# A change to a kernel

A Trainium2 kernel in raw Bass. Each change is traced through the code before it is run; then its result is given, and at the end why.

## The inputs

From the reference program:

~~~python
D_MODEL = 1024
BATCH = 1
SEQ = 256
DEPTH = 2
CHUNK = 64
N_A_LAYERS = DEPTH // 2
N_B_LAYERS = DEPTH - N_A_LAYERS
MIX_WIDTH = D_MODEL
MEM_TOKENS = 256
MEM_HEADS = 4
MEM_WIDTH = D_MODEL // 4
MEM_HEAD_DIM = MEM_WIDTH // MEM_HEADS
A_WIDTH = MIX_WIDTH - MEM_WIDTH
A_HEADS = 4
A_HEAD_DIM = A_WIDTH // A_HEADS
A_CONV = 4
B_HEAD_DIM = 64
B_HEADS = A_WIDTH // B_HEAD_DIM
B_WIDTH = B_HEADS * B_HEAD_DIM
BAND_CHUNKS = 9
BAND = BAND_CHUNKS * CHUNK
KV_PAD = BAND - CHUNK
MAX_REL = 128
REL_SIZE = MAX_REL + CHUNK
D_FF = ((8 * D_MODEL // 3 + 127) // 128) * 128
FFN_CONV = 3
A_IN = 4 * A_WIDTH + 2 * A_HEADS + MEM_WIDTH
B_IN = B_WIDTH + MEM_WIDTH
EPS = 1e-6
D_FF_2 = 2816
N_NORMS = 6
HEAD_DIM = 64
CONV_CH = 512
CONV_K = 31
SWA_HQ = 8
SWA_HKV = 2
SWA_G = SWA_HQ // SWA_HKV
WINDOW = 128
BLK = 128
FOX_H = 16
AB_IN = 2 * CONV_CH + SWA_HQ * HEAD_DIM + 2 * SWA_HKV * HEAD_DIM
AB_OUT = CONV_CH + SWA_HQ * HEAD_DIM
FOX_IN = 3 * FOX_H * HEAD_DIM + FOX_H
NEG = -1e30
def setup_inputs(seed=0):
    out = dict(first_inputs(seed))
    for name, value in second_inputs(seed + 1).items():
        if name != "x":
            out[name + "_2"] = value
    return out
def setup_inputs(seed=0):
    import zlib
    import numpy as np
    out = dict(_drawn_inputs(seed))
    spreads = {}
    factors = {'a_conv_b': 5.126, 'ffn_conv_b': 3.146, 'conv_ln_b_2': 3.628}
    for name, (base, spread) in spreads.items():
        noise = np.random.default_rng([zlib.crc32(name.encode()), seed]).standard_normal(out[name].shape)
        drawn = base * np.exp(spread * noise) if base else spread * noise
        out[name] = __import__('jax').numpy.asarray(drawn.astype(out[name].dtype))
    for name, factor in factors.items():
        out[name] = (out[name] * factor).astype(out[name].dtype)
    return out
~~~

## The kernel

This version passes the check below. Parts that the changes do not touch are left out, as marked.

~~~python
from contextlib import ExitStack
import concourse.bass as bass
from concourse import mybir
F32 = mybir.dt.float32
F32R = mybir.dt.float32r
BF16 = mybir.dt.bfloat16
ALU = mybir.AluOpType
ACT = mybir.ActivationFunctionType
AXX = mybir.AxisListType.X
P = 128
D = 1024
NCH = D // P
SEQ = 256
NTB = SEQ // P
HALF = 512
# ... lines 16 to 20 left out
STEPS = DFF // FW
LAST = STEPS - 1
# ... lines 23 to 34 left out
CONV_K = 31
# ... lines 36 to 38 left out
XW = 4 * (QUADS - 1) + SEQ
# ... lines 40 to 44 left out
NARROW = 264
GROUPS = {"M0": (0, 4, 512), "M1": (4, 4, 512), "GQ": (8, 2, NARROW), "VO0": (10, 4, 512), "VO1": (22, 4, 512),
# ... lines 47 to 81 left out
OUT = {"a": (34, [6, 7, 0, 1, 2, 3, 4, 5], 2), "band": (128, [6, 7, 0, 1, 2, 3, 4, 5], 4),
       "swa": (282, [4, 5, 6, 7, 0, 1, 2, 3], 4), "fox": (446, [0, 1, 2, 3, 4, 5, 6, 7], 4)}
EVENTS = ["a", 0, "band", 1, 2, "swa", 3, 4, "fox", 5]
EV = {name: n for n, name in enumerate(EVENTS)}
POST = 4
FINAL = EV[1]
FREED = {}
def count_releases():
    n = 0
    for name in ORDER:
        a, ns, _ = GROUPS[name]
# ... lines 93 to 108 left out
    for e, name in enumerate(EVENTS):
        slots = [OUT[name][0] + i for i in range(NCH)] if name in OUT else \
# ... lines 111 to 114 left out
        FREED[slots[-1]] = ("acc", 4 * e + 4)
# ... lines 116 to 122 left out
C_MIX, C_FFN, C_KV, C_FINAL, C_ACW, C_ACB, C_AHG = 0, 16, 32, 40, 48, 96, 108
C_NG2, C_LNG, C_LNB = 128, 224, 228
C_FCW = [256, 384]
C_FCB = [256 + 66, 384 + 66]
C_CW, C_CB = 512, 636
NORMS = {"a": (1, 1, 0, C_MIX), 0: (2, 2, 1, C_FFN), "kv": (3, 3, 2, C_KV), "band": (3, 4, 2, C_MIX + 8), "kv2": (3, 5, 2, C_KV),
         1: (4, 6, 3, C_FFN + 8), 2: (5, 7, 5, C_NG2), "swa": (6, 8, 6, C_NG2 + 16), 3: (7, 9, 7, C_NG2 + 32),
         4: (8, 10, 8, C_NG2 + 48), "fox": (9, 11, 9, C_NG2 + 64), 5: (10, 12, 10, C_NG2 + 80)}
N_FINAL = 4
def a_head_rows(h):
    at, left, out = h * A_DH, A_DH, []
    while left:
        n = min(left, P - at % P)
        out.append((at // P, at % P, n))
        at, left = at + n, left - n
    return out
# ... lines 139 to 146 left out
def width(kind):
    return 512 if kind.startswith("mem") else CAUSAL
def cuts(kind):
    return [(0, 256), (256, 512)] if kind.startswith("mem") else [(0, P), (P, CAUSAL)]
def build(nc, x, mem, norm_mix_g, norm_ffn_g, a_w_in, a_gate_b, a_conv_w, a_conv_b, a_head_g, a_w_out,
          kv_norm_g, w_kv, b_w_in, b_rel_bias, b_w_out, mem_w_kv, ffn_w_up, ffn_conv_w, ffn_conv_b,
# ... lines 153 to 156 left out
    with ctx:
        def sb(name, shape, dt=F32):
            return ctx.enter_context(nc.sbuf_tensor(name, shape, dt))
        def sem(name):
            return ctx.enter_context(nc.semaphore(name))
# ... lines 162 to 165 left out
        x_tok = sb("x_tok", [P, NTB, D])
        act_parts = sb("act_parts", [P, 2, NCH, SEQ], F32R)
# ... lines 168 to 185 left out
        ident = sb("ident", [P, P])
# ... lines 187 to 240 left out
        mem_tok = qk[:, 0:8, :].rearrange("p (b c) t -> p b (c t)", b=NTB)
# ... lines 242 to 263 left out
        vtok = vals[:, :].rearrange("p (b f) -> p b f", b=NTB)
        gate_t = [p_sb[:, b, 0:FW] for b in range(NTB)]
        hid_t = [p_sb[:, b, FW:2 * FW] for b in range(NTB)]
        gu_t = [p_sb[:, b, 0:2 * FW] for b in range(NTB)]
        gate_cv = [p_sb[:, b, 512:768].rearrange("p (k t) -> p k t", k=2) for b in range(NTB)]
        gate_f = [p_sb[:, b, 768:1024].rearrange("p (k t) -> p k t", k=2) for b in range(NTB)]
        hid_f = [pt_sb[:, b, 0:FW].rearrange("p (k t) -> p k t", k=2) for b in range(NTB)]
        conv_gate = [cv[:, 2 + b, :] for b in range(NTB)]
        def act_part(part, c, b):
            return act_parts[:, part, c, b * P:(b + 1) * P]
        gate_all = pt_sb[:, 0, 512:1024].rearrange("p (k t) -> p k t", k=2)
        gate_cv_all = pt_sb[:, 1, 512:1024].rearrange("p (k t) -> p k t", k=2)
        gate_act = p_sb[:, 0, 0:512].rearrange("p (k t) -> p k t", k=2)
        hid_all = p_sb[:, 0, 512:1024].rearrange("p (k t) -> p k t", k=2)
        half_sb = [p_sb[:, 1, part * HALF:(part + 1) * HALF].rearrange("p (k t) -> p k t", k=2) for part in range(2)]
        rstd2 = rstd[:, :].rearrange("p (a t) -> p a t", a=1).to_broadcast([P, 2, SEQ])
# ... lines 280 to 283 left out
        def out_whole(kind, c, part):
# ... lines 285 to 288 left out
            if kind.startswith("mem"):
# ... lines 290 to 292 left out
            return act_parts[:, part, c, :]
        def slot_size(t):
            return 4 * NARROW if t in NARROW_SLOTS else 2 * HALF
        two = [ctx.enter_context(nc.psum_tensor(f"two{j}", [P, 1024], F32)) for j in range(4)]
        bank = [two[j // 2][:, j % 2 * 512:(j % 2 + 1) * 512] for j in range(8)]
        acc = [[bank[0], bank[1]], [bank[2], bank[3]]]
# ... lines 299 to 304 left out
        pj, tb, st = bank[4:6], bank[6:8], bank[3]
# ... lines 306 to 308 left out
        place, before = {}, {}
# ... lines 310 to 315 left out
        hi_done = sem("hi_done")
        lo_done = sem("lo_done")
        w_tm = sem("w_tm")
        w_dn = sem("w_dn")
        pj_full = [sem(f"pj_full{b}") for b in range(NTB)]
# ... lines 321 to 324 left out
        xt_full = sem("xt_full")
        ah = sem("ah")
        al = sem("al")
# ... lines 328 to 352 left out
        ff_hi = [sem(f"ff_hi{b}") for b in range(NTB)]
        ff_lo = [sem(f"ff_lo{b}") for b in range(NTB)]
        ff_cp = [sem(f"ff_cp{b}") for b in range(NTB)]
        ff_cv = [sem(f"ff_cv{b}") for b in range(NTB)]
# ... lines 357 to 363 stand in the diff
        vec_const = sem("vec_const")
        par_ps = sem("par_ps")
        par_ready = sem("par_ready")
        qk_tap = sem("qk_tap")
# ... lines 368 to 430 left out
        def cols(c0, c=0, n=1):
            return par[:, c0 + c:c0 + c + n]
        @block.sync
        def _(sp):
            def slot_free(t):
                if t < RING:
                    return
                kind, n = FREED[t - RING]
# ... lines 439 to 448 stand in the diff
            def out_rows(phase, w):
                first, order, _ = OUT[phase]
                for i, c in enumerate(order):
                    slot_free(first + i)
                    sp.dma_start(raw[:, (first + i) % RING, 0:D], w[c * P:(c + 1) * P, :]).then_inc(landed[(first + i) % RING], 16)
            def ffn(f, w_gate, g0, w_up, u0, w_down, between=None):
                gv, uv = by_rows(w_gate), by_rows(w_up)
                for i in range(4):
                    t = FFN_AT[f] + i
                    slot_free(t)
                    dst = raw[:, t % RING, 0:2 * HALF].rearrange("p (k n) -> p k n", k=2)
                    sp.dma_start(dst[:, :, 0:FW], gv[:, 2 * i:2 * i + 2, g0:g0 + FW]).then_inc(landed[t % RING], 16)
                    sp.dma_start(dst[:, :, FW:2 * FW], uv[:, 2 * i:2 * i + 2, u0:u0 + FW]).then_inc(landed[t % RING], 16)
                for s in range(STEPS + 1):
                    if between and s in between:
                        between[s]()
                    if 1 <= s < STEPS:
                        for part, (v, n0) in enumerate(((gv, g0), (uv, u0))):
                            for i in range(2):
                                t = gate_slots(f, s) + 2 * part + i
                                slot_free(t)
                                sp.dma_start(raw[:, t % RING, 0:2 * HALF].rearrange("p (k n) -> p k n", k=4),
                                             v[:, 4 * i:4 * i + 4, n0 + s * FW:n0 + (s + 1) * FW]).then_inc(landed[t % RING], 16)
                    for sd in {LAST - 1: [], LAST: [LAST - 2, LAST - 1]}.get(s, [s - 1] if s else []):
                        for k in range(2):
                            t = down_slots(f, sd) + k
# ... lines 475 to 483 stand in the diff
            group("GQ", a_w_in[0], 4 * A_WIDTH)
            group("VO0", a_w_in[0], 2 * A_WIDTH)
            def part_rows(name, w, n0):
                for i in range(2):
                    t = PART_AT[name] + i
                    slot_free(t)
                    sp.dma_start(raw[:, t % RING, 0:2 * HALF].rearrange("p (k n) -> p k n", k=4),
                                 by_rows(w)[:, 4 * i:4 * i + 4, n0:n0 + SEQ]).then_inc(landed[t % RING], 16)
# ... lines 492 to 495 left out
            group("VO1", a_w_in[0], 2 * A_WIDTH + HALF)
            for name in ("AQ2", "AK2"):
                a_part_rows(name)
            sp.wait_ge(tabr_ready, 1)
            sp.dma_start(tab_dram, tabr).then_inc(tab_out, 16)
            group("VO2", a_w_in[0], 2 * A_WIDTH + 2 * HALF)
            out_rows("a", a_w_out[0])
            def spread_table(h):
                sp.wait_ge(tab_out, 16)
                sp.dma_start(bass.AP(tensor=tab_rows.tensor, offset=h * P * CAUSAL, ap=[[P * CAUSAL, 4], [CAUSAL, P], [1, CAUSAL]]),
                             bass.AP(tensor=tab_dram.tensor, offset=h * 512, ap=[[512, 4], [0, P], [1, CAUSAL]])).then_inc(tab_wide, 16)
            def load_relb(h):
                sp.wait_ge(acc_full, 4 * EV["a"] + 4)
                sp.wait_ge(tab_wide, 48)
# ... lines 510 to 527 left out
            for j in range(2):
                for i in range(4):
# ... lines 530 to 532 left out
                    for part in range(2):
                        n0 = HALF * (1 - part) + j * SEQ
                        sp.dma_start(dst[:, :, part * SEQ:(part + 1) * SEQ],
                                     gu[:, 2 * i:2 * i + 2, n0:n0 + SEQ]).then_inc(landed[t % RING], 16)
            def swap_keys():
                for b in range(NTB):
                    sp.wait_ge(t_free[b], TI["ABK"] + 1)
                sp.dma_start(kswap[0:64, :], qk[64:128, 4, :]).then_inc(kswap_in, 16)
                sp.dma_start(kswap[64:128, :], qk[0:64, 4, :]).then_inc(kswap_in, 16)
# ... lines 542 to 552 left out
            for b in range(NTB):
                for half in range(2):
                    sp.wait_ge(x_upd, 4 * EV[5] + 2 * b + half + 1)
                    sp.dma_start(out[0, b * P:(b + 1) * P, half * HALF:(half + 1) * HALF],
                                 x_tok[:, b, half * HALF:(half + 1) * HALF]).then_inc(stored, 16)
            sp.wait_ge(stored, 16 * 4)
        @block.gpsimd
        def _(pool):
            nc.gpsimd.memset(eps[:, 0:1], EPS)
            nc.gpsimd.memset(eps[:, 1:2], 4 * EPS)
            nc.gpsimd.memset(ident[:, :], 0.0).then_inc(ident_ready, 1)
# ... lines 564 to 647 left out
        def _(act):
            split = [0]
            def splits(upto):
                while split[0] <= min(upto, SLOTS - 1):
                    t = split[0]
                    act.wait_ge(landed[t % RING], LANDED[t])
                    n = slot_size(t)
                    nc.scalar.copy(w_hi[:, t % RING, 0:n], raw[:, t % RING, 0:n]).then_inc(hi_done, 1)
                    split[0] += 1
            def fetch_table(function):
                nc.scalar.activation(fetch[:, :], eps[:, 0:1], function)
            def moment_x(ni, b):
# ... lines 660 to 665 left out
                nc.scalar.activation(junk[:, :], x_tok[:, b, :], ACT.Square, accum_out=ssx[:, b:b + 1]).then_inc(sq_x, 1)
                act.wait_ge(sq_x, 2 * ni + b + 1)
                nc.scalar.activation(ssx[:, b:b + 1], ssx[:, b:b + 1], ACT.Sqrt, bias=eps[:, 0:1], scale=1.0 / D).then_inc(std_x, 1)
            def moment_h0(e, b):
                p, scale = e - POST, (1.0 if EVENTS[e] in OUT else 4.0) / D
# ... lines 671 to 673 left out
                nc.scalar.activation(junk[:, 0:HALF], acc[b][0], ACT.Square, scale=gain, accum_out=ssh[:, b, 0:1]).then_inc(sq_h, 1)
                act.wait_ge(sq_h, 4 * p + 2 * b + 1)
                nc.scalar.activation(msh[:, b:b + 1], ssh[:, b, 0:1], ACT.Identity, bias=bias, scale=scale).then_inc(sum_h, 1)
            def moment_h1(e, b):
                p, scale = e - POST, (1.0 if EVENTS[e] in OUT else 4.0) / D
                gain = 1.0 if EVENTS[e] in OUT else rx[:, b:b + 1]
                act.wait_ge(acc_full, 4 * e + 2 * b + 2)
                nc.scalar.activation(junk[:, HALF:D], acc[b][1], ACT.Square, scale=gain, accum_out=ssh[:, b, 1:2]).then_inc(sq_h, 1)
                act.wait_ge(sq_h, 4 * p + 2 * b + 2)
                act.wait_ge(sum_h, 2 * p + b + 1)
                nc.scalar.activation(msh[:, b:b + 1], ssh[:, b, 1:2], ACT.Sqrt, bias=msh[:, b:b + 1], scale=scale).then_inc(std_h, 1)
# ... lines 685 to 692 stand in the diff
                                             scale=cols(col, c)).then_inc(ah, 1)
            def arrive(e, key, table):
                first = OUT[EVENTS[e]][0] + NCH if EVENTS[e] in OUT else FFN_AT[EVENTS[e]] + 6 * STEPS
                ni = NORMS[key][2]
                fetch_table(ACT.Sqrt)
                def second_block():
                    if e >= POST:
                        moment_h1(e, 1)
# ... lines 701 to 716 left out
            def rx_ready(key, b):
                act.wait_ge(rx_done, 2 * NORMS[key][2] + b + 1)
            def whole(name, b):
                act.wait_ge(pj_full[b], GI[name] + 1)
            def ffn(f, conv):
                first = FFN_AT[f]
                def silu(b):
                    whole(("ffn", f), b)
                    rx_ready(f, b)
                    nc.scalar.activation(gate_t[b], pj[b][:, 0:FW], ACT.Silu, scale=rx[:, b:b + 1]).then_inc(ff_ga[b], 1)
                def hid_hi(b):
                    act.wait_ge(t_full[b], TI[("ffn", f)] + 1)
                    nc.scalar.copy(hid_part(0, b, 0), tb[b][:, 0:2 * P].rearrange("p (k t) -> p k t", k=2)).then_inc(ff_hi[b], 1)
                def take(b):
# ... lines 731 to 733 left out
                    nc.scalar.copy(gu_t[b][:, FW:2 * FW], pj[b][:, FW:2 * FW]).then_inc(pj_free[b], 1)
                def conv_hid(b):
# ... lines 736 to 743 left out
                    nc.scalar.copy(hid_part(0, b, 0), hid_f[b]).then_inc(ff_hi[b], 1)
# ... lines 745 to 751 left out
                def second_half(part, f, s):
# ... lines 753 to 755 left out
                    nc.scalar.copy(half_sb[part], wide_half(part, 1)).then_inc(ff_half[part], 1)
                for s in range(1, STEPS):
# ... lines 758 to 782 left out
                    if s == LAST:
                        act.wait_ge(w_dn, FREED[down_slots(f, LAST - 2) + 1][1])
                    nc.scalar.copy(hid_whole(s, 0), hid_all).then_inc(ff_hid_hi, 1)
# ... lines 786 to 792 left out
            def turned(name, dst, b, n):
                act.wait_ge(t_full[b], TI[name] + 1)
                nc.scalar.copy(dst, tb[b][:, 0:n * P].rearrange("p (k t) -> p k t", k=n)).then_inc(t_free[b], 1)
# ... lines 796 to 812 left out
            def pt_copy(phase, n):
# ... lines 814 to 818 left out
                nc.scalar.copy(pt_sb[:, g % 2, :].rearrange("p (a n) -> p a n", a=2)[:, :, 0:w],
                               place[g][:, :].rearrange("p (a n) -> p a n", a=2)[:, :, 0:w]).then_inc(h_ptc, 1)
            def o_hi(phase, n):
                g, (kind, _, c) = PAIR0[phase] + n, PAIRS[phase][n]
                act.wait_ge(h_o, g + 1)
                nc.scalar.copy(out_whole(kind, c, 0), place[g][:, 0:SEQ]).then_inc(h_ohi, 1)
            def attention(phase, between=None):
                last = len(PAIRS[phase])
                for n in range(last + 2):
# ... lines 828 to 833 left out
                    if between:
                        between(n)
            def log_sigmoid(n, k):
                act.wait_ge(gates_z, n)
                nc.scalar.activation(lf_sb[:, :, 0:k], za_sb[:, :, 0:k], ACT.Exp, scale=-1.0).then_inc(gates_e, 1)
                act.wait_ge(gates_e, 2 * n - 1)
# ... lines 840 to 851 stand in the diff
            splits(5)
            turned("M0", mk[:, 0, :, 0:P], 0, 2)
            splits(7)
            turned("M0", mk[:, 0, :, P:SEQ], 1, 2)
# ... lines 856 to 863 left out
            def take_vo(j, b):
                name = f"VO{j}"
                whole(name, b)
                if j == 0:
                    nc.scalar.activation(vaug[:, b, 0:2, 0:A_DH], pj[b][:, 0:2 * A_DH].rearrange("p (h e) -> p h e", h=2), ACT.Copy,
                                         scale=rx[:, b:b + 1])
                    ins = nc.scalar.activation(vaug[:, b, 2, 0:P], pj[b][:, 2 * A_DH:HALF], ACT.Copy, scale=rx[:, b:b + 1])
                elif j == 1:
                    nc.scalar.activation(vaug[:, b, 2, P:A_DH], pj[b][:, 0:A_DH - P], ACT.Copy, scale=rx[:, b:b + 1])
# ... lines 873 to 877 left out
            def last_tap(name):
                act.wait_ge(fp_taken, PI[name] + 1)
                for m in range(2):
                    c = a_chunk(name) + m
                    ins = nc.scalar.activation(qk[:, c, :], raw_qk[:, m, :], ACT.Identity, bias=cols(C_ACB, c),
                                               scale=cols(C_ACW + 3 * 12, c))
# ... lines 884 to 908 left out
            nc.scalar.activation(emm[:, :, :], emm[:, :, :], ACT.Exp, scale=-1.0).then_inc(gates_em, 1)
# ... lines 910 to 945 left out
            def head_squares(stage):
# ... lines 947 to 955 left out
                nc.scalar.activation(small[:, 1, 4 * stage:4 * stage + 4], small[:, 0, 4 * stage:4 * stage + 4], ACT.Sqrt,
                                     bias=eps[:, 0:1], scale=1.0 / A_DH).then_inc(ml_std, 1)
            def heads_hi(stage):
                for b in range(NTB):
                    act.wait_ge(ml_t, 2 * stage + b + 1)
                    for c in range(3 * stage, 3 * stage + 3):
                        nc.scalar.activation(act_part(0, c, b), hm_turned(b, c), ACT.Copy, scale=cols(C_AHG, c)).then_inc(ml_yhi, 1)
# ... lines 963 to 975 left out
            def hi_chunk(key, c, b):
                nc.scalar.activation(act_part(0, c, b), acc[b][c // 4][:, c % 4 * P:(c % 4 + 1) * P], ACT.Copy,
                                     scale=cols(NORMS[key][3], c)).then_inc(ah, 1)
            def band_hi(b):
                if b == 0:
                    whole("VA", 0)
                for c in range(NCH):
                    if b and c % 4 == 0:
                        act.wait_ge(al, 16 * NORMS["kv"][1] + 8 * b + c + 4)
                    if b and c % 2 == 0:
                        act.wait_ge(w_tm, FREED[108 + c // 2][1]) if c < 6 else whole("VA", 1)
                    hi_chunk("band", c, b)
            def keys_hi(half):
                act.wait_ge(fp_full, PI["Q2"] + 1) if half else act.wait_ge(w_tm, FREED[PART_AT["Q2"]][1])
# ... lines 990 to 1046 left out
            def take_gate(j, b):
                whole(f"GU{j}", b)
                rx_ready("swa", b)
                nc.scalar.activation(conv_gate[b], pj[b][:, 0:SEQ], ACT.Sigmoid,
                                     scale=rx[:, b:b + 1]).then_inc(cv_gate[b], 1)
            def copy_stacked(c, i):
                act.wait_ge(x_full, 4 * c + 2 * i + 1)
                nc.scalar.copy(stacked(c, 2 * i), bank[2][:, 0:XW]).then_inc(x_act, 1)
# ... lines 1055 to 1057 left out
            def conv_out(c):
                act.wait_ge(cv_pe, c + 1)
                nc.scalar.activation(cv[:, c, :], bank[4 + c][:, 0:SEQ], ACT.Identity, bias=cols(C_CB, c)).then_inc(cv_pe_out, 1)
# ... lines 1061 to 1112 left out
            for c in range(CCH):
                act.wait_ge(cv_z, c + 1)
                nc.scalar.activation(sqv[:, c, :], cv[:, c, :], ACT.Silu, bias=cols(C_LNB, c),
                                     scale=cols(C_LNG, c)).then_inc(cv_silu, 1)
                act.wait_ge(cv_silu, c + 1)
                nc.scalar.copy(act_parts[:, 0, c, :], sqv[:, c, :]).then_inc(cv_hi, 1)
# ... lines 1119 to 1159 left out
        def _(dve):
# ... lines 1161 to 1166 left out
            def splits(upto):
                while split[0] <= min(upto, SLOTS - 1):
                    t = split[0]
                    dve.wait_ge(hi_done, t + 1)
                    r, n = t % RING, slot_size(t)
                    nc.vector.tensor_tensor(w_lo[:, r, 0:n], raw[:, r, 0:n], w_hi[:, r, 0:n], ALU.subtract).then_inc(lo_done, 1)
                    split[0] += 1
# ... lines 1174 to 1176 left out
            def rx_ready(key, b):
                dve.wait_ge(rx_done, 2 * NORMS[key][2] + b + 1)
            def normed_lo(key, b, halves=(0, 1)):
                idx, inst, ni, col = NORMS[key]
                for half in halves:
                    dve.wait_ge(ah, 16 * inst + 8 * b + 4 * half + 4)
                    for c in range(4 * half, 4 * half + 4):
                        nc.vector.scalar_tensor_tensor(out=act_part(1, c, b), in0=acc[b][half][:, c % 4 * P:(c % 4 + 1) * P],
                                                       scalar=cols(col, c), in1=act_part(0, c, b), op0=ALU.mult,
                                                       op1=ALU.subtract).then_inc(al, 1)
            def rows(half):
                return slice(half * HALF, (half + 1) * HALF)
            def gained(e, b, half):
                p = e - POST
                if b == 0 and half == 0:
                    dve.wait_ge(gain_in, 16 * (p + 2))
                dve.wait_ge(sq_h, 4 * p + 2 * b + half + 1)
                nc.vector.scalar_tensor_tensor(out=hg[:, b, rows(half)], in0=acc[b][half],
                                               scalar=1.0 if EVENTS[e] in OUT else rx[:, b:b + 1],
                                               in1=post_g[:, rows(half)], op0=ALU.mult, op1=ALU.mult).then_inc(hg_done, 1)
            def added(e, b):
# ... lines 1198 to 1201 left out
                for half in range(2):
                    nc.vector.scalar_tensor_tensor(out=x_tok[:, b, rows(half)], in0=hg[:, b, rows(half)], scalar=rs[:, b:b + 1],
                                                   in1=x_tok[:, b, rows(half)], op0=ALU.mult, op1=ALU.add).then_inc(x_upd, 1)
            def residual(e, b):
                if e < POST:
                    for half in range(2):
                        dve.wait_ge(acc_full, 4 * e + 2 * b + half + 1)
                        nc.vector.scalar_tensor_tensor(out=x_tok[:, b, rows(half)], in0=acc[b][half],
                                                       scalar=1.0 if EVENTS[e] in OUT else rx[:, b:b + 1],
                                                       in1=x_tok[:, b, rows(half)], op0=ALU.mult, op1=ALU.add).then_inc(x_upd, 1)
# ... lines 1212 to 1245 left out
            def ffn(f, conv):
                first = FFN_AT[f]
                def gated(b):
                    dve.wait_ge(ff_ga[b], f + 1)
                    nc.vector.tensor_tensor(hid_t[b], pj[b][:, FW:2 * FW], gate_t[b], ALU.mult).then_inc(pj_free[b], 1)
                def hid_lo(b):
                    dve.wait_ge(ff_hi[b], f + 1)
                    nc.vector.tensor_tensor(hid_part(0, b, 1), tb[b][:, 0:2 * P].rearrange("p (k t) -> p k t", k=2), hid_part(0, b, 0),
                                            ALU.subtract).then_inc(t_free[b], 1)
                def conv_hid(b):
# ... lines 1256 to 1270 left out
                    nc.vector.tensor_tensor(hid_part(0, b, 1), hid_f[b], hid_part(0, b, 0), ALU.subtract).then_inc(ff_lo[b], 1)
# ... lines 1272 to 1286 left out
                for s in range(1, STEPS):
# ... lines 1288 to 1322 left out
                    nc.vector.tensor_tensor(hid_whole(s, 1), hid_all, hid_whole(s, 0), ALU.subtract).then_inc(ff_hid_lo, 1)
# ... lines 1324 to 1374 left out
            def o_lo(phase, n):
                g, (kind, _, c) = PAIR0[phase] + n, PAIRS[phase][n]
                dve.wait_ge(h_ohi, g + 1)
                nc.vector.tensor_tensor(out_whole(kind, c, 1), place[g][:, 0:SEQ], out_whole(kind, c, 0), ALU.subtract).then_inc(h_olo, 1)
            def attention(phase, between=None):
                last = len(PAIRS[phase])
                for n in range(last + 3):
# ... lines 1382 to 1387 left out
                    if between:
                        between(n)
            def gate_logits(name, key, b, lo, n, bias):
                dve.wait_ge(pj_full[b], GI[name] + 1)
                rx_ready(key, b)
                nc.vector.scalar_tensor_tensor(out=z_sb[:, b, 0:n], in0=pj[b][:, lo:lo + n], scalar=rx[:, b:b + 1], in1=bias,
# ... lines 1394 to 1400 left out
            def sigmoid_end(n, k, zcol):
                dve.wait_ge(gates_e, 2 * n)
                nc.vector.scalar_tensor_tensor(out=lf_sb[:, :, 0:k], in0=z_sb[:, :, zcol:zcol + k], scalar=0.0,
                                               in1=za_sb[:, :, 0:k], op0=ALU.min, op1=ALU.subtract).then_inc(gates_lf, 1)
            def take_mem(j, b):
# ... lines 1406 to 1418 stand in the diff
            take_mem(0, 0)
            take_mem(0, 1)
            dve.wait_ge(par_ps, 1)
            nc.vector.tensor_copy(par[:, 0:512], acc[1][0])
            dve.wait_ge(par_ps, 2)
            nc.vector.tensor_copy(par[:, 512:640], acc[1][1][:, 0:P]).then_inc(par_ready, 1)
# ... lines 1425 to 1438 left out
            def take_gq(b):
                gate_logits("GQ", "a", b, 0, GATES, gate_b[:, :])
                nc.vector.tensor_scalar(tk[:, b, 0:SEQ], pj[b][:, GATES:NARROW], rx[:, b:b + 1], None, ALU.mult).then_inc(pj_free[b], 1)
            def a_logs():
# ... lines 1443 to 1445 left out
                nc.vector.tensor_tensor(a_tok[:, :, :], z_sb[:, :, 0:4], fv, ALU.subtract).then_inc(gates_a, 1)
# ... lines 1447 to 1512 left out
            def heads_lo(stage):
                for b in range(NTB):
                    dve.wait_ge(ml_yhi, 6 * stage + 3 * b + 3)
                    for c in range(3 * stage, 3 * stage + 3):
                        nc.vector.scalar_tensor_tensor(out=act_part(1, c, b), in0=hm_turned(b, c), scalar=cols(C_AHG, c),
                                                       in1=act_part(0, c, b), op0=ALU.mult, op1=ALU.subtract).then_inc(ml_ylo, 1)
# ... lines 1519 to 1599 left out
            def lo_chunk(key, c, b):
                nc.vector.scalar_tensor_tensor(out=act_part(1, c, b), in0=acc[b][c // 4][:, c % 4 * P:(c % 4 + 1) * P],
                                               scalar=cols(NORMS[key][3], c), in1=act_part(0, c, b), op0=ALU.mult,
                                               op1=ALU.subtract).then_inc(al, 1)
            def band_lo(b):
                for c in range(NCH):
                    if c % 4 == 0:
                        dve.wait_ge(ah, 16 * NORMS["band"][1] + 8 * b + c + 4)
                    lo_chunk("band", c, b)
            def keys_lo(half):
                for b in range(NTB):
                    dve.wait_ge(ah, 16 * NORMS["kv2"][1] + 8 * half + 4 * b + 4)
# ... lines 1612 to 1618 left out
            dve.wait_ge(rstd_ps, SPREAD.index("kv") + 1)
# ... lines 1620 to 1727 left out
            for c in range(CCH):
                nc.vector.tensor_tensor(cv[:, c, :], cv[:, c, :], bank[4][:, 0:SEQ], ALU.subtract).then_inc(cv_c, 1)
# ... lines 1730 to 1733 left out
            for c in range(CCH):
                dve.wait_ge(cv_hi, c + 1)
                nc.vector.tensor_tensor(act_parts[:, 1, c, :], sqv[:, c, :], act_parts[:, 0, c, :], ALU.subtract).then_inc(cv_lo, 1)
# ... lines 1737 to 1809 left out
        def _(pe):
            def mm(dst, a, w, start, stop):
                return nc.tensor.matmul(dst, a, w, start=start, stop=stop, skip_group_check=True)
            def slot_ready(t):
                pe.wait_ge(lo_done, t + 1)
            def whole_slot(t, k):
                n = slot_size(t) // k
                return [w[:, t % RING, 0:k * n].rearrange("p (k n) -> p k n", k=k) for w in (w_hi, w_lo)]
            def project(name, b, between=None):
                a, ns, n = GROUPS[name]
                per = NCH // ns
                if GI[name]:
                    pe.wait_ge(pj_free[b], GI[name])
                for k in range(NCH):
                    t = a + k // per
                    if between and k in between:
                        for work in between[k]:
                            work()
                    if k % per == 0:
                        slot_ready(t)
                    hi, lo = whole_slot(t, per)
                    mm(pj[b][:, 0:n], act_part(0, k, b), hi[:, k % per, :], k == 0, False)
                    mm(pj[b][:, 0:n], act_part(0, k, b), lo[:, k % per, :], False, False)
                    ins = mm(pj[b][:, 0:n], act_part(1, k, b), hi[:, k % per, :], False, k == NCH - 1)
                    if b and k % per == per - 1 and k < NCH - 1:
                        ins.then_inc(w_tm, 1)
                ins.then_inc(pj_full[b], 1)
            def first_project(name, b, key, mid=None):
                a, ns, n = GROUPS[name]
                per, inst = NCH // ns, NORMS[key][1]
                if GI[name]:
                    pe.wait_ge(pj_free[b], GI[name])
                for k in range(NCH):
                    if k % per == 0:
                        slot_ready(a + k // per)
                    hi, lo = whole_slot(a + k // per, per)
                    pe.wait_ge(ah, 16 * inst + 8 * b + k + 1)
# ... lines 1847 to 1850 left out
                for k in range(NCH):
                    hi, lo = whole_slot(a + k // per, per)
                    pe.wait_ge(al, 16 * inst + 8 * b + k + 1)
                    ins = mm(pj[b][:, 0:n], act_part(1, k, b), hi[:, k % per, :], False, k == NCH - 1)
                    if b and k % per == per - 1 and k < NCH - 1:
                        ins.then_inc(w_tm, 1)
                ins.then_inc(pj_full[b], 1)
            def turn(name, b, n, src=None):
# ... lines 1859 to 1862 left out
                for c in range(n):
                    ins = nc.tensor.transpose(tb[b][:, c * P:(c + 1) * P], src[:, c * P:(c + 1) * P], ident[:, :])
                ins.then_inc(t_full[b], 1)
            def turn_x(key, b):
                idx = NORMS[key][0]
                for half in range(2):
                    if idx == 1:
                        pe.wait_ge(x_in[b], 16)
                    elif idx - 2 == FINAL:
                        pe.wait_ge(x_fin, 2 * b + half + 1)
                    else:
                        pe.wait_ge(x_upd, 4 * (idx - 2) + 2 * b + half + 1)
# ... lines 1875 to 1881 stand in the diff
                    ins = nc.tensor.matmul(dst[:, b * P:(b + 1) * P], rx[:, b:b + 1].to_broadcast([P, P]), ident[:, :],
                                           start=True, stop=True, skip_group_check=True)
                ins.then_inc(rstd_ps, 1)
            def part(name, dst, i, normed=None):
                t = PART_AT[name] + i
                slot_ready(t)
                hi, lo = whole_slot(t, 4)
                for k in range(4):
                    c = 4 * i + k
                    if normed:
                        pe.wait_ge(ah, normed(c))
                        pe.wait_ge(al, normed(c))
                    for j in range(2):
                        d, w = dst[:, j * SEQ:(j + 1) * SEQ], slice(j * P, (j + 1) * P)
                        mm(d, hi[:, k, w], act_parts[:, 0, c, :], c == 0 and j == 0, False)
                        mm(d, hi[:, k, w], act_parts[:, 1, c, :], False, False)
                        ins = mm(d, lo[:, k, w], act_parts[:, 0, c, :], False, c == NCH - 1)
                ins.then_inc(fp_full if i else w_tm, 1)
            def ffn(f, conv):
                def turn_hid(b):
                    turn(("ffn", f), b, 4 if conv else 2, gu_t[b] if conv else hid_t[b])
                def gate_or_up(s, part):
# ... lines 1904 to 1914 left out
                    for i in range(2):
                        t = gate_slots(f, s) + 2 * part + i
                        slot_ready(t)
                        hi, lo = whole_slot(t, 4)
# ... lines 1919 to 1930 left out
                        ins.then_inc(gu_full if i else w_tm, 1)
                def down(s, b, halves=(0, 1)):
                    if s:
                        pe.wait_ge(ff_hid_lo, later(f, s))
                    elif conv:
                        pe.wait_ge(ff_lo[b], f + 1)
                    else:
                        pe.wait_ge(t_free[b], TI[("ffn", f)] + 1)
                    for half in halves:
                        for k in range(2):
                            t = down_slots(f, s) + k
                            slot_ready(t)
                            hi, lo = whole_slot(t, 2)
                            h_hi, h_lo = hid_part(s, b, 0)[:, k, :], hid_part(s, b, 1)[:, k, :]
                            end = s == LAST and k == 1
                            mm(acc[b][half], h_hi, hi[:, half, :], s == 0 and k == 0, False)
                            mm(acc[b][half], h_hi, lo[:, half, :], False, False)
                            ins = mm(acc[b][half], h_lo, hi[:, half, :], False, end)
                            if end:
                                ins.then_inc(acc_full, 1)
                            elif b and half:
                                ins.then_inc(w_dn, 1)
# ... lines 1953 to 1955 left out
                spread_rstd(f, acc[0][0])
# ... lines 1957 to 1960 left out
                for s in range(1, LAST - 1):
                    down(s - 1, 0)
                    down(s - 1, 1)
                    gate_or_up(s + 1, 0)
                    gate_or_up(s + 1, 1)
                gate_or_up(LAST, 0)
# ... lines 1967 to 1976 stand in the diff
                slot_ready(t)
                ready(c, b)
                hi, lo = whole_slot(t, 2)
                kind = "mem" if phase in ("a", "band") and c >= ACH else phase
                a_hi, a_lo = (out_whole(kind, c, part)[:, b * P:(b + 1) * P] for part in range(2))
                end = i == NCH - 1
                for half in halves:
                    mm(acc[b][half], a_hi, hi[:, half, :], i == 0, False)
                    mm(acc[b][half], a_hi, lo[:, half, :], False, False)
                    ins = mm(acc[b][half], a_lo, hi[:, half, :], False, end)
# ... lines 1987 to 1990 left out
            def out_end(phase, ready, b):
                for half in range(2):
                    for i in range(NCH - 2, NCH):
                        out_chunk(phase, ready, i, b, [half])
# ... lines 1995 to 2051 left out
            def attention(phase, between=None):
                last = len(PAIRS[phase])
                for n in range(last + 2):
# ... lines 2055 to 2060 left out
                    if between:
                        between(n)
            def cumulate(n, k):
                pe.wait_ge(gates_lf, n)
                nc.tensor.matmul(st[:, 64:64 + k], tri[:, 0:P], lf_sb[:, 0, 0:k], start=True, stop=True)
                nc.tensor.matmul(st[:, 64 + k:64 + 2 * k], tri[:, P:2 * P], lf_sb[:, 0, 0:k], start=True, stop=False)
                nc.tensor.matmul(st[:, 64 + k:64 + 2 * k], tri[:, 0:P], lf_sb[:, 1, 0:k], start=False, stop=True).then_inc(gates_c, 1)
            def all_taken(name, last_turn):
                for b in range(NTB):
# ... lines 2070 to 2085 stand in the diff
                if n in (3, 4):
                    ins.then_inc(par_ps, 1)
            turn("M0", 0, 2)
            project("M1", 0)
            turn("M0", 1, 2)
            turn_x("a", 0)
            project("M1", 1)
# ... lines 2093 to 2098 left out
            def a_turn():
                pe.wait_ge(gates_a, 1)
                for b in range(NTB):
                    ins = nc.tensor.transpose(st[0:A_HEADS, SEQ + b * P:SEQ + (b + 1) * P], a_tok[:, b, :], ident[:, :])
# ... lines 2103 to 2150 left out
            def a_ready(c, b):
                if c < ACH:
                    pe.wait_ge(ml_ylo, 6 * (c // 3) + 3 * b + c % 3 + 1)
            def a_out(i, b):
                out_chunk("a", a_ready, i, b)
# ... lines 2156 to 2207 left out
            project("VO2", 0)
            keys_queries(2)
            keys_queries(3)
            project("VO2", 1)
# ... lines 2212 to 2214 left out
            a_out(0, 0)
            a_out(1, 0)
            pe.wait_ge(ml_h, 2)
            a_out(0, 1)
            turn_heads(0)
            a_out(1, 1)
# ... lines 2221 to 2230 stand in the diff
            def band_normed(c):
                return 16 * NORMS["band"][1] + NCH + c + 1
            def keys_normed(c):
                return 16 * NORMS["kv2"][1] + 8 * (c // 4) + 4 + c % 4 + 1
# ... lines 2235 to 2244 left out
            turn_x("kv", 0)
            first_project("VA", 0, "kv", lambda: turn_x("kv", 1))
            first_project("VA", 1, "kv")
            spread_rstd("kv", bank[6])
# ... lines 2249 to 2315 left out
            def stack(c, i):
# ... lines 2317 to 2319 left out
                for g in range(2):
                    if m:
                        pe.wait_ge(x_dve if g else x_act, m)
                    for b in range(NTB):
                        for r in range(4):
                            lo, hi = (0, CONV_K + P - r) if b == 0 else (CONV_K + P - r, XW)
# ... lines 2326 to 2497 left out
~~~

## The check

Each version is built for the chip and then run in the instruction-level simulator with its race detector on. The run must end, and the outputs must be finite and agree with the reference within bounds. A version can fail by a data race, a semaphore race, a deadlock, NaN or inf, wrong values, a read of memory that it has not written, or a refusal by the build. The simulator fills memory that was never written with NaN and refuses most reads of bytes that still belong to an earlier tile.

## Change 1, to the kernel above

~~~diff
--- before.py
+++ after.py
@@ -357,7 +357,7 @@
         ident_ready = sem("ident_ready")
         prow_clear = sem("prow_clear")
         params_in = sem("params_in")
-        mem_in = [sem(f"mem_in{b}") for b in range(NTB)]
+        mem_in = [sem("mem_in0_left"), sem("mem_in0_right"), sem("mem_in1")]
         x_in = [sem(f"x_in{b}") for b in range(NTB)]
         small_in = sem("small_in")
         consts = sem("consts")
@@ -439,10 +439,10 @@
                 sp.wait_ge({"tm": w_tm, "pj": pj_full[1], "gu": gu_full, "fp": fp_full, "dn": w_dn, "acc": acc_full}[kind], n)
             def by_rows(w):
                 return w.rearrange("(k p) n -> p k n", p=P)
-            def group(name, w, n0):
+            def group(name, w, n0, some=None):
                 a, ns, n = GROUPS[name]
                 k, v = NCH // ns, by_rows(w)
-                for i in range(ns):
+                for i in some or range(ns):
                     slot_free(a + i)
                     sp.dma_start(raw[:, (a + i) % RING, 0:k * n].rearrange("p (k n) -> p k n", k=k),
                                  v[:, i * k:(i + 1) * k, n0:n0 + n]).then_inc(landed[(a + i) % RING], 16)
@@ -475,9 +475,12 @@
                             slot_free(t)
                             c = 2 * sd + k
                             sp.dma_start(raw[:, t % RING, 0:D], w_down[c * P:(c + 1) * P, :]).then_inc(landed[t % RING], 16)
-            for b in range(NTB):
-                sp.dma_start(mem_tok[:, b, :], mem[0, b * P:(b + 1) * P, :]).then_inc(mem_in[b], 16)
-            group("M0", mem_w_kv[0], 0)
+            for half in range(2):
+                sp.dma_start(mem_tok[:, 0, half * HALF:(half + 1) * HALF],
+                             mem[0, 0:P, half * HALF:(half + 1) * HALF]).then_inc(mem_in[half], 16)
+            group("M0", mem_w_kv[0], 0, [0, 1])
+            sp.dma_start(mem_tok[:, 1, :], mem[0, P:2 * P, :]).then_inc(mem_in[2], 16)
+            group("M0", mem_w_kv[0], 0, [2, 3])
             for b in range(NTB):
                 sp.dma_start(x_tok[:, b, :], x[0, b * P:(b + 1) * P, :]).then_inc(x_in[b], 16)
             group("M1", mem_w_kv[1], 0)
@@ -685,8 +688,9 @@
             def normed_hi(key, b, between=None):
                 idx, inst, ni, col = NORMS[key]
                 for half in range(2):
-                    act.wait_ge(xt_full, 4 * idx + 2 * b + half + 1)
                     for c in range(4 * half, 4 * half + 4):
+                        if c % 2 == 0:
+                            act.wait_ge(xt_full, 4 + 8 * (idx - 1) + 4 * b + c // 2 + 1)
                         if between and c == 6:
                             between()
                         nc.scalar.activation(act_part(0, c, b), acc[b][half][:, c % 4 * P:(c % 4 + 1) * P], ACT.Copy,
@@ -840,12 +844,17 @@
                 nc.scalar.activation(za_sb[:, :, 0:k], lf_sb[:, :, 0:k], ACT.Ln, bias=1.0).then_inc(gates_e, 1)
             act.wait_ge(ident_ready, 1)
             fetch_table(ACT.Sqrt)
-            for b in range(NTB):
-                for half in range(2):
-                    act.wait_ge(xt_full, 2 * b + half + 1)
-                    nc.scalar.copy(act_parts[:, 0, 4 * half:4 * half + 4, b * P:(b + 1) * P],
-                                   acc[b][half].rearrange("p (k t) -> p k t", k=4)).then_inc(ah, 4)
-                splits(2 * b + 1)
+            def mem_hi(b, half):
+                act.wait_ge(xt_full, 2 * b + half + 1)
+                nc.scalar.copy(act_parts[:, 0, 4 * half:4 * half + 4, b * P:(b + 1) * P],
+                               acc[b][half].rearrange("p (k t) -> p k t", k=4)).then_inc(ah, 4)
+            mem_hi(0, 0)
+            splits(0)
+            mem_hi(0, 1)
+            splits(1)
+            mem_hi(1, 0)
+            mem_hi(1, 1)
+            splits(3)
             for b in range(NTB):
                 moment_x(0, b)
             fetch_table(ACT.Exp)
@@ -1406,13 +1415,18 @@
                 dve.wait_ge(pj_full[b], GI[f"M{j}"] + 1)
                 nc.vector.tensor_copy(tk[:, b, 0:SEQ], pj[b][:, 0:SEQ])
                 nc.vector.tensor_copy(mv[:, j, b, :], pj[b][:, SEQ:HALF]).then_inc(pj_free[b], 1)
-            for b in range(NTB):
-                for half in range(2):
-                    dve.wait_ge(ah, 8 * b + 4 * half + 4)
-                    nc.vector.tensor_tensor(act_parts[:, 1, 4 * half:4 * half + 4, b * P:(b + 1) * P],
-                                            acc[b][half].rearrange("p (k t) -> p k t", k=4),
-                                            act_parts[:, 0, 4 * half:4 * half + 4, b * P:(b + 1) * P], ALU.subtract).then_inc(al, 4)
-                splits(2 * b + 1)
+            def mem_lo(b, half):
+                dve.wait_ge(ah, 8 * b + 4 * half + 4)
+                nc.vector.tensor_tensor(act_parts[:, 1, 4 * half:4 * half + 4, b * P:(b + 1) * P],
+                                        acc[b][half].rearrange("p (k t) -> p k t", k=4),
+                                        act_parts[:, 0, 4 * half:4 * half + 4, b * P:(b + 1) * P], ALU.subtract).then_inc(al, 4)
+            mem_lo(0, 0)
+            splits(0)
+            mem_lo(0, 1)
+            splits(1)
+            mem_lo(1, 0)
+            mem_lo(1, 1)
+            splits(3)
             for b in range(NTB):
                 root_x(0, b)
             splits(5)
@@ -1875,7 +1889,8 @@
                     for c in range(4):
                         ins = nc.tensor.transpose(acc[b][half][:, c * P:(c + 1) * P],
                                                   x_tok[:, b, (4 * half + c) * P:(4 * half + c + 1) * P], ident[:, :])
-                    ins.then_inc(xt_full, 1)
+                        if c % 2:
+                            ins.then_inc(xt_full, 1)
             def spread_rstd(key, dst):
                 for b in range(NTB):
                     pe.wait_ge(rx_done, 2 * NORMS[key][2] + b + 1)
@@ -1967,10 +1982,11 @@
                 gate_or_up(LAST, 1)
                 down(LAST - 2, 0)
                 down(LAST - 2, 1)
-                for b in range(NTB):
-                    for half in range(2):
-                        down(LAST - 1, b, [half])
-                        down(LAST, b, [half])
+                down(LAST - 1, 0)
+                down(LAST, 0)
+                for half in range(2):
+                    down(LAST - 1, 1, [half])
+                    down(LAST, 1, [half])
             def out_chunk(phase, ready, i, b, halves=(0, 1)):
                 first, order, _ = OUT[phase]
                 c, t = order[i], first + i
@@ -2070,16 +2086,38 @@
                     pe.wait_ge(pj_free[b], GI[name] + 1)
                     pe.wait_ge(t_free[b], TI[last_turn] + 1)
             pe.wait_ge(ident_ready, 2)
-            for b in range(NTB):
-                pe.wait_ge(mem_in[b], 16)
-                for half in range(2):
-                    for c in range(4):
-                        ins = nc.tensor.transpose(acc[b][half][:, c * P:(c + 1) * P],
-                                                  mem_tok[:, b, (4 * half + c) * P:(4 * half + c + 1) * P], ident[:, :])
-                    ins.then_inc(xt_full, 1)
-            for b in range(NTB):
-                pe.wait_ge(al, 8 * b + 8)
-                project("M0", b)
+            def turn_mem(b, half):
+                pe.wait_ge(mem_in[2] if b else mem_in[half], 16)
+                for c in range(4):
+                    ins = nc.tensor.transpose(acc[b][half][:, c * P:(c + 1) * P],
+                                              mem_tok[:, b, (4 * half + c) * P:(4 * half + c + 1) * P], ident[:, :])
+                ins.then_inc(xt_full, 1)
+            def first_slot(b, i):
+                a, ns, n = GROUPS["M0"]
+                per = NCH // ns
+                hi, lo = whole_slot(a + i, per)
+                pe.wait_ge(hi_done, a + i + 1)
+                pe.wait_ge(al, 8 * b + (4 if i < 2 else 8))
+                for k in range(per):
+                    c = per * i + k
+                    mm(pj[b], act_part(0, c, b), hi[:, k, :], c == 0, False)
+                    mm(pj[b], act_part(1, c, b), hi[:, k, :], False, False)
+                slot_ready(a + i)
+                for k in range(per):
+                    c = per * i + k
+                    ins = mm(pj[b], act_part(0, c, b), lo[:, k, :], False, c == NCH - 1)
+                if i == ns - 1:
+                    ins.then_inc(pj_full[b], 1)
+                elif b:
+                    ins.then_inc(w_tm, 1)
+            turn_mem(0, 0)
+            turn_mem(0, 1)
+            first_slot(0, 0)
+            turn_mem(1, 0)
+            turn_mem(1, 1)
+            first_slot(0, 1)
+            for b, i in ((1, 0), (1, 1), (0, 2), (1, 2), (0, 3), (1, 3)):
+                first_slot(b, i)
             pe.wait_ge(params_in, 16 * 16)
             for n in range(PARAM_TILES):
                 ins = nc.tensor.transpose(acc[1][n // 4][:, n % 4 * P:(n % 4 + 1) * P], prow[:, n, :], ident[:, :])
@@ -2221,10 +2259,12 @@
             for i in range(2, 4):
                 a_out(i, 0)
             turn_heads(1)
+            a_out(4, 0)
+            a_out(2, 1)
+            a_out(3, 1)
+            a_out(5, 0)
+            out_end("a", a_ready, 0)
             for i in range(4, NCH - 2):
-                a_out(i, 0)
-            out_end("a", a_ready, 0)
-            for i in range(2, NCH - 2):
                 a_out(i, 1)
             out_end("a", a_ready, 1)
             ffn(0, True)
~~~

### Trace

1. Hunks in order.
- `mem_in` becomes three semaphores.
- `group` takes a slot subset `some`.
- SP loads block 0 of `mem_tok` in two halves, then M0 slots [0,1], then block 1, then M0 slots [2,3].
- `normed_hi` (ACT) waits on `xt_full` at c = 0, 2, 4, 6 with a new count; it reads `acc[b][half]`.
- ACT `mem_hi` and DVE `mem_lo` are reordered among `splits`.
- `turn_x` (PE) increments `xt_full` at c = 1 and c = 3 instead of once per half; it writes `acc[b][half]`.
- The FFN tail for block 0 runs both halves per `down` call; it touches `acc_full` and `w_dn`.
- PE `turn_mem` and `first_slot` replace `project("M0", b)`; they touch `pj`, `hi_done`, `al`, `lo_done`, `w_tm` and `pj_full`.
- The `a_out` calls are reordered; they touch `acc` and `ml_ylo`.

2. SP loads. `mem_in[0]` and `mem_in[1]` each take one DMA of columns 0:512 and 512:1024 of block 0. `mem_in[2]` takes the whole of block 1. `turn_mem` waits on `mem_in[2] if b else mem_in[half]` at 16, and reads columns `(4*half+c)*P`, which lie in that half. Each semaphore has one DMA, so 16 means the data has landed. `some or range(ns)` yields slots 0,1 and then 2,3, all four in the old order. All are below `RING`, going by `slot_free`'s early return and the old flow.

3. Start-up on ACT, DVE and PE: is there a cycle?
- PE `turn_mem(0,0)` and `turn_mem(0,1)` bring `xt_full` to 1, then 2.
- ACT runs `mem_hi(0,0)` (`ah`=4), `splits(0)` (`hi_done`=1), `mem_hi(0,1)` (`ah`=8) and `splits(1)`.
- DVE runs `mem_lo(0,0)` (`al`=4) and `splits(0)` (`lo_done`=1).
- `first_slot(0,0)` needs `hi_done`≥1, `al`≥4 and `lo_done`≥1, all reachable.
- `turn_mem(1,*)` then brings `xt_full` to 3 and 4, into banks 2 and 3, which nothing has touched yet.
- `first_slot(0,1)` needs `hi_done`≥2, `al`≥4 and `lo_done`≥2. DVE `splits(1)` follows `mem_lo(0,1)`, which needs only `ah`≥8.
- (1,0) and (1,1) need `al`≥12, which comes from `mem_lo(1,0)` after `mem_hi(1,0)` waits `xt_full`≥3, already issued.
- (0,2) needs `hi_done`≥3 from ACT `splits(3)` after `xt_full`≥4.

Every wait is met by work issued earlier, so no cycle forms.

4. `first_slot` data. With per = 2, slot i covers chunks 2i and 2i+1. For i<2 the chunks are 0..3 (half 0), covered by `al`≥8b+4. For i≥2 they are 4..7, covered by 8b+8. The DVE write of part 1 followed `dve.wait_ge(ah, …)`, so part 0 is covered too. `pj[0]` is bank 4 and `pj[1]` is bank 5, each with one `start` at `c == 0`; interleaving two groups in separate banks keeps the written-bits apart. `w_tm` is raised for b=1 at i = 0, 1, 2, three times. The old `project` raised it at k = 1, 3, 5, also three times. In the order (0,0), (0,1), (1,0), (1,1), (0,2), (1,2), each b=1 use follows the b=0 use of that slot, so the release stays valid. The later parameter transposes into `acc[1]` follow `pe.wait_ge(al, 16)` in (1,2), after DVE has finished reading banks 2 and 3.

5. `xt_full` counts. The memory phase leaves it at 4. Each `turn_x` now adds 4 per block and 8 per key. For key "a" (idx 1), b=0, the increments reach 5 (half 0, c=1), 6 (half 0, c=3), 7 (half 1, c=1) and 8. The waits `4 + 8*(idx-1) + 4*b + c//2 + 1` give 5, 6, 7, 8 at c = 0, 2, 4, 6. For b=1 they give 9..12. For idx 3 the base is 20, after two keys of 8. For idx 10, b=1, c=6 the wait is 4+72+4+4 = 84 = 4+80. The counts agree. Other waits on `xt_full`, if any, are in lines left out.

6. What the finer wait exposes. `acc[0][0]` is `bank[0]`, a [128, 512] fp32 region, one 2 KiB bank. `turn_x` writes it with four transposes, `acc[b][half][:, c*P:(c+1)*P]`, each over all 128 partitions.
- Before the change, the ACT read waited for the increment on c=3, so the bank was complete.
- Now ACT passes `act.wait_ge(xt_full, 5)` when the c=1 transpose completes, and issues `activation(act_part(0, 0, 0), acc[0][0][:, 0:128], …)` and then c=1 on columns 128:256.
- PE has no wait between c=1 and c=2. It goes on writing columns 256:384 and 384:512 of bank 0.

Does any line order the ACT reads against those two writes? ACT waits for value 6 only at c=2, after issuing the reads of c=0 and c=1. PE waits on `ah` only later, in `first_project`. The waits left out at lines 1875 to 1880 precede the transposes. The waits in `arrive` lines 701 to 716 are not printed and come from code where one wait per half sufficed.

The Trainium skill, "PSUM — Partial Sum Buffer", states that a TensorE write and a ScalarE read on the same bank and quadrant collide even at disjoint columns, and that guards must go by bank × quadrant, not by address. The pair is unordered in bank 0, again at value 7 in bank 1, and in banks 2 and 3 for b=1, at every `normed_hi`.

7. FFN tail. Block 0 now runs `down(LAST-1, 0)` over both halves and then `down(LAST, 0)`. `end` fires at s==LAST, k==1, for half 0 and then half 1, so `acc_full` keeps the order 4e+1, 4e+2, 4e+3, 4e+4. After 4e+1, PE writes only `acc[0][1]`, a different bank from the `acc[0][0]` that readers take. `w_dn` needs `b and half`, and block 1's order is unchanged.

8. `a_out` order. Block 0 runs i = 0..5 and then 6, 7; block 1 runs 0..3, then 4, 5, then 6, 7. Each index appears once per block, with `i == 0` first. `a_out(2,1)` has c=0 and waits `ml_ylo`≥4. `a_out(4,0)` has c=2 and waits ≥3. `a_out(5,0)` has c=3 and waits ≥7, after `turn_heads(1)` is issued. Stage-0 counts 1..6 depend on `turn_heads(0)`, issued earlier. Slot releases at lines 1987 to 1990 are left out; (2,1) and (3,1) still follow (2,0) and (3,0), and stay in index order.

9. Weighing. The DMA split, the M0 start-up, the counts and both reorders close on printed lines. The one open fault is step 6: ScalarE reads columns 0:256 of a PSUM bank while TensorE's transposes to columns 256:512 of the same bank are unordered with it. It is first met at key "a", bank 0, and recurs at every norm. The forecast is a PSUM bank conflict reported as a data race.

Verdict before the run: it fails with a data race (chance of passing: 14 in 100).

### Result

The version failed with a data race.

~~~text
PsumBankConflict: PSUM bank conflict (core 0): Activation READ(two0) and the earlier PE WRITE(two0) both use PSUM bank 0, partitions 0-31, and nothing orders them: the earlier instruction is PE instruction #101 and engine Activation is only synchronized with PE instructions through #99.
Prior Instruction I-7534 :  PE Matmult out=[dt.float32@two0_set+384:[[1024, 128], [1, 128]]] in=[dt.float32@ident_set:[[128, 128], [1, 128]], dt.float32@x_tok_set+384:[[2048, 128], [1, 128]]] start_tensor_calc=True stop_tensor_calc=True is_transpose=True tile_size=(128, 128) tile_position=(0, 0)  update:S[xt_full]++1
Current Instruction I-1290 : ACT Activation wait:S[xt_full]>=5 out=[dt.float32r@act_parts_set:[[4096, 128], [1, 128]]] in=[dt.float32@two0_set:[[1024, 128], [1, 128]], 0, dt.float32@par_set:[[640, 128], [1, 1]], 0] func=ActivationFunctionType.Copy  update:S[ah]++1
~~~

## Trying a fix

Step 6 found this fault. PE instruction #101 is the c=3 transpose (`two0+384`, `x_tok+384`); the Activation's `xt_full>=5` covers PE only through #99, the c=1 transpose. Bank 0 is shared, so the handover must be one increment and one wait per half.

~~~diff
--- before.py
+++ after.py
@@ -689,7 +689,6 @@
                 idx, inst, ni, col = NORMS[key]
                 for half in range(2):
+                    act.wait_ge(xt_full, 4 * idx + 2 * b + half + 1)
                     for c in range(4 * half, 4 * half + 4):
-                        if c % 2 == 0:
-                            act.wait_ge(xt_full, 4 + 8 * (idx - 1) + 4 * b + c // 2 + 1)
                         if between and c == 6:
                             between()
@@ -1890,6 +1889,5 @@
                         ins = nc.tensor.transpose(acc[b][half][:, c * P:(c + 1) * P],
                                                   x_tok[:, b, (4 * half + c) * P:(4 * half + c + 1) * P], ident[:, :])
-                        if c % 2:
-                            ins.then_inc(xt_full, 1)
+                    ins.then_inc(xt_full, 1)
             def spread_rstd(key, dst):
                 for b in range(NTB):
~~~

ACT now enters a half only after its fourth transpose, so no TensorE write to that bank remains unordered. The count closes: 4 after the memory phase, then 5 to 8 for idx 1, as `4 * idx + 2 * b + half + 1` expects. The split loads, `first_slot`, the FFN tail and the `a_out` order stay. A second fault there, or in left-out slot waits, could have been hidden by this early stop, but their printed counts and banks close. Chance of passing: 85 in 100.

The patched version passed the check.

The pass bears out the cause; the patched version was not run on a chip. It cures the fault: the increment again stands behind a half's last write. Given up is ACT's start after two transposes; the split loads, `first_slot` and both reorders stay, none tested alone. "must be one increment and one wait per half" is too strong: two increments per half would do as well if ACT waited for the second of them before its first read of that half.

## Why change 1 failed

The Trainium skill, "PSUM — Partial Sum Buffer", decides it: a TensorE write and a ScalarE read on one bank and quadrant collide even at disjoint columns. Before the change, the single increment after c=3 protected the read. The same page reports an error status and wrong reads on a chip, so a hardware run could be expected to end with that status and wrong values wherever the two accesses overlap (not run).

The trace in hindsight. Step 6 decided it, but it also holds a false sentence: lines 1875 to 1880 are not left out and are not waits; they stand in the diff and begin with the transpose loop of `turn_x`. The message shows that for key "a" no unprinted wait ordered the read; it does not show what the waits in `arrive` do for later keys. Step 9's "recurs at every norm" overstates: the printed `band_hi` reads `acc` without an `xt_full` wait and does not go through `normed_hi`. In step 7, "PE writes only `acc[0][1]`" after 4e+1 is too narrow, since block 1's banks follow; they too differ from `acc[0][0]`. The counts of step 5 hold for the failing version; the patched version goes back to two increments per block. Steps 2 and 8 rested partly on left-out lines, so "close on printed lines" in step 9 claims too much; the patched version keeps what they traced, and it passed.

To carry over. When a semaphore increment is moved earlier within a run of PE writes into PSUM, work out which bank the released reader touches and whether any later write of that run lands in the same bank and quadrant with nothing to order it against the read. Disjoint columns give no protection.
